# A change to a kernel

A Trainium2 kernel in Tile. Each change is traced through the code before it is run; then its result is given, and at the end why.

## The inputs

From the reference program:

~~~python
D_MODEL = 2048
BATCH = 1
SEQ = 256
DEPTH = 1
GLA_HEADS = 4
GLA_DK = D_MODEL // (2 * GLA_HEADS)
GLA_DV = D_MODEL // GLA_HEADS
GLA_RANK = 16
GLA_TAU = 16.0
GLA_CHUNK = 64
FOX_HEADS = 8
FOX_DH = 128
FOX_BLOCK = 128
D_FF = 5632
CONV_W = 3
PLE_DIM = 256
LN_EPS = 1e-5
RMS_EPS = 1e-6
ALPHA = (2 * DEPTH) ** 0.25
BETA = (8 * DEPTH) ** -0.25
GLA_QK = GLA_HEADS * GLA_DK
GLA_V = GLA_HEADS * GLA_DV
FOX_W = FOX_HEADS * FOX_DH
SPLITS = (GLA_QK, GLA_QK, GLA_V, GLA_V, GLA_RANK,
          FOX_W, FOX_W, FOX_W, FOX_HEADS,
          D_MODEL, D_MODEL)
N_IN = sum(SPLITS)
kernel_name = "hybrid_gla_fox_gated_merge_deepnorm"
_drawn_inputs = setup_inputs
def setup_inputs(seed: int = 0) -> dict:
    key = jax.random.key(seed)
    ks = jax.random.split(key, 24)
    f32 = jnp.float32
    def nrm(k, shape, scale):
        return jax.random.normal(k, shape, f32) * scale
    L = DEPTH
    return {
        "x": nrm(ks[0], (BATCH, SEQ, D_MODEL), 1.0),
        "p": nrm(ks[1], (DEPTH, BATCH, SEQ, PLE_DIM), 1.0),
        "w_in": nrm(ks[2], (L, D_MODEL, N_IN), D_MODEL ** -0.5),
        "w_gla_lr": nrm(ks[3], (L, GLA_RANK, GLA_QK), GLA_RANK ** -0.5),
        "b_gla_lr": nrm(ks[4], (L, GLA_QK), 0.1),
        "gla_norm_g": 1.0 + nrm(ks[5], (L, GLA_DV), 0.02),
        "b_forget": jax.random.uniform(ks[6], (L, FOX_HEADS), f32, 1.0, 5.0),
        "w_branch_gla": nrm(ks[7], (L, GLA_V, D_MODEL), GLA_V ** -0.5),
        "w_branch_fox": nrm(ks[8], (L, FOX_W, D_MODEL), FOX_W ** -0.5),
        "w_out": nrm(ks[9], (L, D_MODEL, D_MODEL), BETA * D_MODEL ** -0.5),
        "ln1_g": 1.0 + nrm(ks[10], (L, D_MODEL), 0.02),
        "ln1_b": nrm(ks[11], (L, D_MODEL), 0.02),
        "w_gate": nrm(ks[12], (L, D_MODEL, D_FF), D_MODEL ** -0.5),
        "w_up": nrm(ks[13], (L, D_MODEL, D_FF), D_MODEL ** -0.5),
        "conv_w": nrm(ks[14], (L, CONV_W, D_FF), CONV_W ** -0.5),
        "conv_b": nrm(ks[15], (L, D_FF), 0.02),
        "w_down": nrm(ks[16], (L, D_FF, D_MODEL), BETA * D_FF ** -0.5),
        "ln2_g": 1.0 + nrm(ks[17], (L, D_MODEL), 0.02),
        "ln2_b": nrm(ks[18], (L, D_MODEL), 0.02),
        "w_ple_gate": nrm(ks[19], (L, D_MODEL, D_MODEL), D_MODEL ** -0.5),
        "w_ple_proj": nrm(ks[20], (L, PLE_DIM, D_MODEL), BETA * PLE_DIM ** -0.5),
    }
def setup_inputs(seed=0):
    import zlib
    import numpy as np
    out = dict(_drawn_inputs(seed))
    spreads = {}
    factors = {'w_gla_lr': 3.426,
     'b_gla_lr': 8.0,
     'gla_norm_g': 8.0,
     'ln1_g': 2.847,
     'ln1_b': 2.868,
     'conv_b': 8.0,
     'ln2_g': 2.95,
     'ln2_b': 2.962}
    for name, (base, spread) in spreads.items():
        noise = np.random.default_rng([zlib.crc32(name.encode()), seed]).standard_normal(out[name].shape)
        drawn = base * np.exp(spread * noise) if base else spread * noise
        out[name] = __import__('jax').numpy.asarray(drawn.astype(out[name].dtype))
    for name, factor in factors.items():
        out[name] = (out[name] * factor).astype(out[name].dtype)
    return out
~~~

## The kernel

This version passes the check below. Parts that the changes do not touch are left out, as marked.

~~~python
from contextlib import ExitStack
import numpy as np
import concourse.bass as bass
import concourse.tile as tile
from concourse import mybir
from concourse._compat import with_exitstack
F32 = mybir.dt.float32
F32R = mybir.dt.float32r
BF16 = mybir.dt.bfloat16
U8 = mybir.dt.uint8
AF = mybir.ActivationFunctionType
ALU = mybir.AluOpType
AX = mybir.AxisListType
PSUM = bass.MemoryType.PSUM
DRAM = bass.MemoryType.DRAM
P = 128
D = 2048
S = 256
DFF = 5632
NF = DFF // P
H = 4
DK = 256
FH = 8
TAU = 16.0
ALPHA = 2 ** 0.25
LN_EPS = 1e-5
RMS_EPS = 1e-6
NEG = -1.0e30
NS = 1048
P_STAT = 5000
P_LN1 = (2000, 2000)
P_LN2 = (4000, 1000)
ZN_DVE = (0,)
AFF_DVE = (0, 2)
LN_ORDER = (1, 0, 3, 2)
GROWS = 96
PAD = 16
LPAD = 24
XSTAT = (*range(32, 64), *range(120, 136), *range(224, 284))
S8W = 2048
DN0 = 224
DNP = (1, 2, 4, 5, 7, 8, 10, 11, 13, 14, 16, 18)
DNW = (DNP, DNP[1:-1])
COMB0 = 6
LATE_LO = (137, 138)
PIN_LO = (270, 271)
WH = 1152
HSTEP = 48
OFF = dict(gq=0, gk=1024, gv=2048, gr=4096, glr=6144, fq=6160, fk=7184, fv=8208,
           ff=9232, ma=9240, mb=11288)
@with_exitstack
def tile_block(ctx: ExitStack, tc: tile.TileContext, wu, xw, wfv, wpp, xT_in, x_in, pT_in, wlr,
               chan, gnorm, lng, ident_in, mask_in, cmask_in, out):
    nc = tc.nc
    cst = ctx.enter_context(tc.tile_pool(name="cst", bufs=1))
    wide = ctx.enter_context(tc.tile_pool(name="wide", bufs=6))
    big = ctx.enter_context(tc.tile_pool(name="big", bufs=15))
    ring = ctx.enter_context(tc.tile_pool(name="ring", bufs=4))
    sm = ctx.enter_context(tc.tile_pool(name="sm", bufs=2))
    early = ctx.enter_context(ExitStack())
    ec = early.enter_context(tc.tile_pool(name="ec", bufs=1))
    pmm = ctx.enter_context(tc.tile_pool(name="pmm", bufs=6, space=PSUM))
    pmx = ctx.enter_context(tc.tile_pool(name="pmx", bufs=2, space=PSUM))
    dr = ctx.enter_context(tc.tile_pool(name="dr", bufs=1, space=DRAM))
    chn = cst.tile([P, chan.shape[1]], F32, name="chn")
    ident = cst.tile([P, P], F32, name="ident")
    mhalf = cst.tile([P, 1], F32, name="mhalf")
    st1 = [cst.tile([P, 4, 6], F32, name=f"st1{t}") for t in range(2)]
    st20 = cst.tile([P, 4, 6], F32, name="st20")
    pad = cst.tile([P, PAD], F32, name="pad")
    def s8(shape, dt=F32, name=None):
        t = big.tile([P, S8W], dt, tag="S8", name=name)
        n = int(np.prod(shape[1:]))
        t = t[:shape[0], :n]
        if len(shape) == 3:
            return t.rearrange("p (a b) -> p a b", b=shape[2])
        if len(shape) == 4:
            return t.rearrange("p (a b c) -> p a b c", b=shape[2], c=shape[3])
        return t
    def w_tile(tag, dt, name, u):
        if tag == "lo":
            return wide.tile([P, 1024], dt, tag=tag, name=name)
        o = 0 if u in XSTAT else HSTEP
        return wide.tile([P, WH], dt, tag=tag, name=name)[:, o:o + 1024]
    def t1(name):
        return sm.tile([P, 256], F32, tag="t1", bufs=6, name=name)
    def t2(name):
        return sm.tile([P, 512], F32, tag="t2", bufs=6, name=name)
    def mmtile(name):
        return pmm.tile([P, 512], F32, tag="mm", name=name)
    def mxtile(name):
        return pmx.tile([P, 512], F32, tag="mx", name=name)
    def copy(o, i, scale=1.0):
        nc.scalar.activation(o, i, AF.Copy, bias=0.0, scale=scale)
    ctx.enter_context(tc.manual_schedule(engines={mybir.EngineType.SP}))
    w0 = wide.tile([P, 1024], F32, tag="lo", name="w0")[:, 0:384]
    nc.scalar.dma_start(w0, xw[256 * P:640 * P].rearrange("(p n) -> p n", n=384))
    tc.keep_in_program_order(nc.scalar.preload_act_table_set("natural_log_exp_and_others"))
    warm = sm.tile([P, 512], BF16, tag="t1", bufs=6, name="warm")
    nc.vector.memset(warm, 0.0)
    pw_ = mmtile("warm_ps")
    for _ in range(8):
# ... lines 103 to 108 left out
    tsd = dr.tile([len(units7), P, 1024], F32, name="tsd")
    def prep_seven(u):
        low = ring.tile([P, 1024], F32, tag="raw", bufs=4, name=f"raw{u}")
        top = s8([P, 1536], name=f"top{u}")
        nc.sync.dma_start(low, wu[u, :, 0:1024])
        nc.sync.dma_start(top[:, 0:1024], tsd[tsi[u]])
        nc.sync.dma_start(top[:, 1024:1536], wu[u, :, 1536:2048])
        his, los, ts = [], [], []
        def split(hi, lo, b):
            copy(hi, b)
            nc.vector.tensor_tensor(lo, b, hi.bitcast(F32), ALU.subtract)
        def sevenths(h, b):
            t = s8([P, 2, 1024], F32R, name=f"ts{u}_{h}")
            split(t[:, 0, :], t[:, 1, :], b)
            ts.insert(0, t)
        for h, b in enumerate((top[:, 1024:1536], low)):
            hi = w_tile("hi", F32R, f"hi{u}_{h}", u)
            lo = w_tile("lo", F32R, f"lo{u}_{h}", u)
            n = b.shape[1]
            his.append(hi)
            los.append(lo)
            if h == 0:
                sums[u](hi[:, 512:1024], lo[:, 512:1024])
            split(hi[:, 0:n], lo[:, 0:n], b)
        pair = low.rearrange("p (a b) -> p a b", b=512)
        nc.vector.tensor_tensor(pair, pair, top[:, 512:1024].unsqueeze(1).broadcast_to([P, 2, 512]),
                                ALU.subtract)
        sevenths(1, top[:, 0:1024])
        sevenths(0, low)
        ready[u] = (his, los, ts)
    def prep():
        u = n_prep[0]
        n_prep[0] += 1
        if u in sums:
            prep_seven(u)
            return
        his, los = [], []
        for h in range(2):
            raw = ring.tile([P, 1024], F32, tag="raw", bufs=4, name=f"raw{u}_{h}")
            nc.sync.dma_start(raw, wu[u, :, h * 1024:(h + 1) * 1024])
            hi = w_tile("hi", F32R, f"hi{u}_{h}", u)
            c = nc.scalar.activation(hi, raw, AF.Copy, bias=0.0, scale=1.0)
            if h == 0 and u > DN0:
                tc.keep_in_program_order(c)
            lo = w_tile("lo", F32R, f"lo{u}_{h}", u)
            def rest(lo=lo, raw=raw, hi=hi):
                return nc.vector.tensor_tensor(lo, raw, hi.bitcast(F32), ALU.subtract)
            if u in LATE_LO:
                later.setdefault(u, []).append(rest)
            elif u in PIN_LO:
                tc.keep_in_program_order(rest())
            else:
                rest()
            his.append(hi)
            los.append(lo)
        ready[u] = (his, los)
    n_used = [0]
    NU = wu.shape[0]
    def unit(ahead=3):
        u = n_used[0]
        n_used[0] += 1
        while n_prep[0] < min(NU, u + ahead):
            prep()
        return ready.pop(u)
    xT = [s8([P, 4, 512], F32R, name=f"xT{g}") for g in range(4)]
    def load_x(g, k0, k1):
        for k in range(k0, k1, 2):
            e = slice(k, k + 2)
            raw = t2("xraw").rearrange("p (k t) -> p k t", t=S)
            nc.sync.dma_start(raw, xT_in[2 * g + k // 2].rearrange("p (k t) -> p k t", t=S))
            copy(xT[g][:, e, 0:256], raw)
            nc.vector.tensor_tensor(xT[g][:, e, 256:512], raw,
                                    xT[g][:, e, 0:256].bitcast(F32), ALU.subtract)
    c_blr, c_bf = 0, 8
    c_g1, c_b1, c_g2, c_b2 = 9, 25, 41, 57
    c_cw = 73
    c_cb = c_cw + 3 * NF
    mask = ec.tile([P, 8, 256], U8, name="mask")
    cmask = ec.tile([P, 256], F32, name="cmask")
    gnb = ec.tile([P, 512], F32, name="gnb")
    reset = ec.tile([P, 256], F32, name="reset")
    ones = ec.tile([P, P], F32R, name="ones")
    gSt = ec.tile([P, 256], F32R, name="gSt")
# ... lines 192 to 195 left out
    def load_consts():
        nc.sync.dma_start(ident, ident_in)
        nc.sync.dma_start(chn, chan)
        nc.sync.dma_start(cmask, cmask_in)
    def load_consts2():
        nc.sync.dma_start(gnb, gnorm.broadcast_to([P, 512]))
        for i in range(2):
            maskf = ring.tile([P, 4, 256], F32, tag="raw", bufs=4, name=f"maskf{i}")
            nc.sync.dma_start(maskf, mask_in[:, 8 * i:8 * i + 8, :].rearrange(
                "p (l t) n -> p l (t n)", t=2))
            nc.gpsimd.tensor_copy(mask[:, 4 * i:4 * i + 4, :], maskf)
    def w_unit(ps, hi, lo, act, kts, first, last, hoff=0):
        n = len(kts)
        for i, kt in enumerate(kts):
            a = act[kt // 4]
            w0 = (hoff + i) * P
            nc.tensor.matmul(ps, lhsT=hi[i // 8 if hoff == 0 else 0][:, w0 % 1024:w0 % 1024 + P],
                             rhs=a[:, kt % 4, :], start=first and i == 0, stop=False)
            nc.tensor.matmul(ps[:, 256:512],
                             lhsT=lo[i // 8 if hoff == 0 else 0][:, w0 % 1024:w0 % 1024 + P],
                             rhs=a[:, kt % 4, 0:256], start=False, stop=last and i == n - 1)
    def w_phase(ps, hi, lo, act, t, kts, part=slice(None)):
        p4 = ps.rearrange("p (s t n) -> p s t n", s=2, t=2)
        for kt in kts[part]:
            a = act[kt // 4][:, kt % 4, :]
            w = slice(kt % 8 * P, kt % 8 * P + P)
            nc.tensor.matmul(p4[:, :, t, :], lhsT=hi[kt // 8][:, w],
                             rhs=a.rearrange("p (s t n) -> p s t n", s=2, t=2)[:, :, t, :],
                             start=t == 0 and kt == kts[0], stop=False)
            if t == 1:
                nc.tensor.matmul(ps[:, 256:512], lhsT=lo[kt // 8][:, w], rhs=a[:, 0:256],
                                 start=False, stop=kt == kts[-1])
    def comb(ps, o, scale=1.0):
        tmp = t1("tmp")
        copy(tmp, ps[:, 256:512], scale)
        a = ps[:, 0:256]
        if len(o.shape) == 3:
            a, tmp = [v.rearrange("p (t n) -> p t n", t=2) for v in (a, tmp)]
        if scale == 1.0:
            nc.vector.tensor_tensor(o, a, tmp, ALU.add)
        else:
            nc.vector.scalar_tensor_tensor(o, a, scale, tmp, ALU.mult, ALU.add)
    def x_mm(banks, w, a, toks, first, last, cs=(0, 1), part=None):
        hi, lo = w
        for t in toks:
            ah = a[:, t * P:t * P + P]
            al = a[:, 256 + t * P:256 + t * P + P]
            for i, (x, v) in enumerate(((ah, hi), (ah, lo), (al, hi))):
                for c in cs:
                    bs = banks[t][c]
                    m = 512 // len(bs)
                    for j in range(len(bs)) if part is None else (part,):
                        o = c * 512 + j * m
                        nc.tensor.matmul(bs[j][:, 0:m], lhsT=x, rhs=v[:, o:o + m],
                                         start=first and i == 0, stop=last and i == 2)
    def seven(banks, ms, w, act, kt, first, last):
        (h0, h1), (l0, l1), ts = w
        a0, a1 = [act[k // 4][:, k % 4, :] for k in (kt, kt + 1)]
# ... lines 254 to 269 left out
    def x_sums(ae, ao, o):
        d = [o[:, i * P:i * P + P] for i in range(4)]
        a11, a21, a12, a22 = ae[:, 0:P], ae[:, P:256], ao[:, 0:P], ao[:, P:256]
        for dst, a, b, op in ((d[0], a21, a22, ALU.add), (d[1], d[0], a11, ALU.subtract),
                              (d[2], a21, a11, ALU.subtract), (d[3], a12, d[1], ALU.subtract)):
            nc.vector.tensor_tensor(dst, a, b, op)
    mixers = []
    def pull(n):
        for _ in range(n):
            while mixers:
                try:
                    next(mixers[0])
                    break
                except StopIteration:
                    mixers.pop(0)
    def x_half(name, act, K, evac, pulls=0, head=0, tail=0, mid=None, done=None, end=None,
               fine=False, ws=(), joined=None):
        ms = []
        banks = [[[mmtile(f"{name}_{t}{c}")] for c in range(2)] for t in range(2)]
        if fine:
            banks[1][1].append(mxtile(f"{name}_11b"))
        n = K // 2
        def mm(i, w, toks, cs=(0, 1), part=None):
            for j in range(2):
                kt = 2 * i + j
                x_mm(banks, (w[0][j], w[1][j]), act[kt // 4][:, kt % 4, :], toks,
                     kt == 0, kt == K - 1, cs, part)
        us = [unit() for _ in range(head)]
        for t in range(2):
            for i, w in enumerate(us):
                mm(i, w, (t,))
        for i in range(head, n - tail):
            if i in ws:
                if i == ws[0]:
                    ms.extend(mmtile(f"{name}m{j}") if j % 2 == 0 else mxtile(f"{name}m{j}")
                              for j in range(4))
                seven(banks, ms, unit(), act, 2 * i, i == ws[0], i == ws[-1])
                if i == ws[-1]:
                    joined(ms)
            else:
                mm(i, unit(), (0, 1))
            pull(pulls)
            if mid is not None and i in mid:
                mid[i]()
        us = [unit() for _ in range(tail)]
        def tail_mm(t, c, i):
            mm(n - tail + i, us[i], (t,), (c,))
            if i == tail - 1:
                evac(t, c, banks[t][c][0])
        if end is not None:
            end(tail_mm)
            return
        for t in range(2):
            for c in range(2):
                bs = banks[t][c]
                for j, ps in enumerate(bs):
                    for i, w in enumerate(us):
                        mm(n - tail + i, w, (t,), (c,), j)
                    if len(bs) == 1:
                        evac(t, c, ps)
                    else:
                        evac(t, c, ps[:, 0:256], (256 * j, 256 * j + 256))
            if done is not None:
                done(t)
    def log_sigmoid(z, o, m, n):
        az = t2("az")
        nc.scalar.activation(az[:m, :n], z, AF.Abs, bias=0.0, scale=1.0)
        nc.scalar.activation(az[:m, :n], az[:m, :n], AF.Exp, bias=0.0, scale=-1.0)
        nc.scalar.activation(az[:m, :n], az[:m, :n], AF.Ln, bias=1.0, scale=1.0)
        nc.vector.scalar_tensor_tensor(o, z, 0.0, az[:m, :n], ALU.min, ALU.subtract)
# ... lines 340 to 342 left out
    def fv_split(hi, lo, raw, e):
        copy(hi[:, e], raw)
        nc.vector.tensor_tensor(lo[:, e], raw, hi[:, e].bitcast(F32), ALU.subtract)
    def fv_places(u, h):
        return s8([P, NS], F32R, name=f"fvhi{u}_{h}"), s8([P, NS], F32R, name=f"fvlo{u}_{h}")
    def fv_prep(u, hs=(0, 1)):
        his, los = [], []
        for h in hs:
            raw = wide.tile([P, WH], F32, tag="hi", name=f"fvraw{u}_{h}")[:, 0:NS]
            hi, lo = fv_places(u, h)
            nc.sync.dma_start(raw, wfv[u, h])
            fv_split(hi, lo, raw, slice(0, NS))
            his.append(hi)
            los.append(lo)
        return his, los
# ... lines 358 to 360 left out
    w1 = wide.tile([P, 1024], F32, tag="lo", name="w1")[:, 0:920]
    nc.sync.dma_start(w1, xw[640 * P:].rearrange("(p n) -> p n", n=920))
    def x_split(k, x):
        xk = xT[0][:, k, :]
        copy(xk[:, 0:256], x)
        nc.vector.tensor_tensor(xk[:, 256:512], x, xk[:, 0:256].bitcast(F32), ALU.subtract)
# ... lines 367 to 376 left out
        hi, lo = fvu[u]
# ... lines 378 to 424 left out
    cd = dr.tile([FH, 256], F32, name="cd")
# ... lines 426 to 434 left out
    zl = sm.tile([FH, 1], F32, tag="zl", bufs=1, name="zl")
# ... lines 436 to 441 left out
    ct = sm.tile([P, 2 * FH], F32, tag="ct", bufs=1, name="ct")
    zc_ = ec.tile([FH, 256], F32, name="zc")
    nc.vector.tensor_copy(zc_, zf[:, :256])
    def fox_columns():
        pct = mxtile("pct")
        for t in range(2):
            nc.tensor.transpose(pct[:, 8 * t:8 * t + FH], zc_[:, t * P:t * P + P],
                                ident[:FH, :FH])
        copy(ct, pct[:, 0:2 * FH])
    gq, gk, gb = [s8([P, H, 512], name=n) for n in ("gq", "gk", "gb")]
    gt = sm.tile([P, H, 2, 1], F32, tag="gt", bufs=1, name="gt")
# ... lines 453 to 475 left out
    def gates_gen():
        for h in range(H):
            gla_gates(h)
            yield
        fox_columns()
    mixers.append(gates_gen())
    ofT = [s8([P, 4, 512], F32R, name=f"ofT{i}") for i in range(2)]
    def fox_gen():
        lgs, sts, ptss = {}, {}, {}
        halves = ((256, 128), (0, 256))
        def logits(h):
# ... lines 487 to 496 left out
            st = sts[h] = sm.tile([P, 8], F32, tag="fst", name="fst")
            nc.vector.tensor_reduce(st[:, 0:1], lg[:, 256:384], AX.X, ALU.max, negate=True)
            nc.vector.tensor_reduce(st[:, 1:2], lg[:, 0:256], AX.X, ALU.max, negate=True)
        def softmax(h):
            lg, st = lgs[h], sts.pop(h)
            for t, (o, n) in enumerate(halves):
                nc.scalar.activation(lg[:, o:o + n], lg[:, o:o + n], AF.Exp,
                                     bias=st[:, t:t + 1], scale=1.0,
                                     accum_out=st[:, 2 + t:3 + t])
            nc.vector.reciprocal(st[:, 4:6], st[:, 2:4])
            for t, (o, n) in enumerate(halves):
                nc.vector.tensor_scalar(lg[:, o:o + n], lg[:, o:o + n], st[:, 4 + t:5 + t],
                                        None, ALU.mult)
        def turn(h):
            lg = lgs.pop(h)
            pt = mxtile(f"pt{h}")
            for i, d in enumerate((1, 2, 0)):
                nc.tensor.transpose(pt[:, d * P:d * P + P], lg[:, i * P:i * P + P], ident)
            pts = ptss[h] = t2("pts")[:, 0:384]
            copy(pts, pt[:, 0:384])
        def values(h):
            pts = ptss.pop(h)
            po = mxtile(f"po{h}")
            nc.tensor.matmul(po[:, 0:256], lhsT=fv[:, 0, h * P:h * P + P], rhs=pts[:, 0:256],
                             start=True, stop=False)
            nc.tensor.matmul(po[:, 128:256], lhsT=fv[:, 1, h * P:h * P + P],
                             rhs=pts[:, 256:384], start=False, stop=True)
            dst = ofT[h // 4][:, h % 4, :]
            copy(dst[:, 0:256], po[:, 0:256])
            nc.vector.tensor_tensor(dst[:, 256:512], po[:, 0:256],
                                    dst[:, 0:256].bitcast(F32), ALU.subtract)
# ... lines 528 to 542 left out
    for nm, dst, sc in (("fq", fq, P ** -0.5), ("fk", fk, 1.0)):
# ... lines 544 to 554 left out
    for nm, dst, sc in (("q", gq, 1.0 / 16.0), ("k", gk, 1.0)):
# ... lines 556 to 568 left out
    def a_gen():
        it = 0
        for h in range(H):
            q, k, b = gq[:, h, :], gk[:, h, :], gb[:, h, :]
            A = at[h] = at_all[:, h, :]
# ... lines 574 to 579 left out
            phl = sm.tile([P, 2, 2, P], F32R, tag="t2", bufs=6, name="phl")
# ... lines 581 to 589 left out
            for lev in range(1, 9):
                L = 1 << lev
# ... lines 592 to 636 left out
    for nh in range(2):
        def ev_v(t, c, ps, nh=nh):
            copy(vg[2 * nh + c][:, 0, t, :], ps)
        x_half(f"gv{nh}", xT, 16, ev_v, pulls=2)
    for nh in range(2):
        def ev_r(t, c, ps, nh=nh):
            th = t2("th")
            nc.scalar.activation(th, ps, AF.Tanh, bias=0.0, scale=0.5)
            nc.vector.scalar_tensor_tensor(th, th, 1.0, ps, ALU.add, ALU.mult)
            nc.vector.scalar_tensor_tensor(vg[2 * nh + c][:, 1, t, :], th, 0.5, gnb,
                                           ALU.mult, ALU.mult)
        x_half(f"gr{nh}", xT, 16, ev_r, pulls=2)
    oT = [None] * H
    def o_gen():
        parts, ogs = {}, {}
        def split(h):
            vs = s8([P, 2, 2, 512], F32R, name=f"vs{h}")
            copy(vs[:, 0], vg[h][:, 0])
            nc.vector.tensor_tensor(vs[:, 1], vg[h][:, 0], vs[:, 0].bitcast(F32), ALU.subtract)
            ah, al = [sm.tile([P, 384], F32R, tag="t2", bufs=6, name=n) for n in ("ath", "atl")]
            copy(ah, at[h])
            nc.vector.tensor_tensor(al, at[h], ah.bitcast(F32), ALU.subtract)
            parts[h] = vs, ah, al
        def product(h):
            vs, ah, al = parts.pop(h)
            for t in range(2):
# ... lines 663 to 669 left out
                st = sm.tile([P, 2], F32, tag="gst", name="gst")
# ... lines 671 to 676 left out
                nc.vector.scalar_tensor_tensor(og, po, st[:, 1:2], vg[h][:, 1, t, :],
                                               ALU.mult, ALU.mult)
        def turn(h):
            oT[h] = s8([P, 4, 512], F32R, name=f"oT{h}")
            for t in range(2):
                og = ogs.pop((h, t))
                pt = mxtile(f"gt{h}_{t}")
                for i in range(4):
                    nc.tensor.transpose(pt[:, i * P:i * P + P], og[:, i * P:i * P + P], ident)
                split_T(pt, oT[h], t)
        for h in range(H):
# ... lines 688 to 693 left out
            yield
    def split_T(pt, dst, t):
        p3 = pt.rearrange("p (k t) -> p k t", t=P)
        hi = dst[:, :, t * P:t * P + P]
        copy(hi, p3)
        nc.vector.tensor_tensor(dst[:, :, 256 + t * P:256 + t * P + P], p3,
                                hi.bitcast(F32), ALU.subtract)
# ... lines 701 to 703 left out
        hi, lo = unit()
# ... lines 705 to 708 left out
        nc.scalar.activation(dst, dst, AF.Tanh, bias=0.0, scale=0.5)
# ... lines 710 to 713 left out
    late = ctx.enter_context(tc.tile_pool(name="late", bufs=1))
    late.tile([P, LPAD], F32, name="lpad")
    mT = [s8([P, 4, 512], F32R, name=f"mT{i}") for i in range(4)]
    fhl = None
    for n in range(16):
        hi, lo = unit()
# ... lines 720 to 724 left out
        j = n % 2
        w_unit(psb, fhl[0][j:j + 1], fhl[1][j:j + 1], ofT, range(8), True, True)
        ya = t1("ya")
        yb = t1("yb")
# ... lines 729 to 735 left out
        dst = mT[n // 4][:, n % 4, :]
        copy(dst[:, 0:256], ya, 0.5)
        nc.vector.scalar_tensor_tensor(dst[:, 256:512], ya, 0.5, dst[:, 0:256].bitcast(F32),
                                       ALU.mult, ALU.subtract)
    x1d = dr.tile([2, P, 2048], F32, name="x1d")
    ppd = dr.tile([2, P, 1024], F32, name="ppd")
    def ln_out(zs, stats, t, act_out, cg, cb, nm, prio):
        z = zs[t]
        mv = sm.tile([P, 8], F32, tag="mv", name="mv")
        with tc.high_priority(P_STAT):
            nc.vector.bn_aggr(mv[:, 0:2], stats[t])
            nc.vector.tensor_scalar(mv[:, 2:3], mv[:, 1:2], LN_EPS, None, ALU.add)
            nc.gpsimd.tensor_tensor(mv[:, 3:4], mv[:, 2:3], mhalf, ALU.pow)
            nc.vector.tensor_scalar(mv[:, 4:5], mv[:, 0:1], -1.0, mv[:, 3:4], ALU.mult, ALU.mult)
        with tc.high_priority(prio):
            for g in range(4):
                zc = z[:, g * 512:g * 512 + 512]
                if g in ZN_DVE:
                    nc.vector.tensor_scalar(zc, zc, mv[:, 0:1], mv[:, 3:4], ALU.subtract,
                                            ALU.mult)
                else:
                    nc.scalar.activation(zc, zc, AF.Identity, scale=mv[:, 3:4], bias=mv[:, 4:5])
                pt = mxtile(f"pt{nm}{t}{g}")
                for i in range(4):
                    nc.tensor.transpose(pt[:, i * P:i * P + P], zc[:, i * P:i * P + P], ident)
                y = t2("lny").rearrange("p (k t) -> p k t", t=P)
                for i in range(4):
                    kt = 4 * g + i
                    gc, bc = chn[:, cg + kt:cg + kt + 1], chn[:, cb + kt:cb + kt + 1]
                    src = pt[:, i * P:i * P + P]
                    if i % 2:
                        nc.scalar.activation(y[:, i, :], src, AF.Identity, scale=gc, bias=bc)
                    else:
                        nc.vector.tensor_scalar(y[:, i, :], src, gc, bc, ALU.mult, ALU.add)
                hi = act_out[g][:, :, t * P:t * P + P]
                copy(hi, y)
                nc.vector.tensor_tensor(act_out[g][:, :, 256 + t * P:256 + t * P + P], y,
                                        hi.bitcast(F32), ALU.subtract)
    def ln_steps(zs, stats, t, act_out, gb_, cg, cb, nm):
        z = zs[t]
        mv = sm.tile([P, 8], F32, tag="mv", name="mv")
        def stat():
            with tc.high_priority(P_STAT):
                nc.vector.bn_aggr(mv[:, 0:2], stats[t])
                nc.vector.tensor_scalar(mv[:, 2:3], mv[:, 1:2], LN_EPS, None, ALU.add)
                nc.gpsimd.tensor_tensor(mv[:, 3:4], mv[:, 2:3], mhalf, ALU.pow)
                nc.vector.tensor_scalar(mv[:, 4:5], mv[:, 0:1], -1.0, mv[:, 3:4],
                                        ALU.mult, ALU.mult)
        def norm(g, keep=lambda ins: None):
            e = slice(g * 512, g * 512 + 512)
            zc = z[:, e]
            with tc.high_priority(P_LN1[t]):
                if g in AFF_DVE:
                    keep(nc.vector.scalar_tensor_tensor(zc, zc, mv[:, 0:1], gb_[0][:, e],
                                                        ALU.subtract, ALU.mult))
                    nc.vector.scalar_tensor_tensor(zc, zc, mv[:, 3:4], gb_[1][:, e],
                                                   ALU.mult, ALU.add)
                else:
                    keep(nc.scalar.activation(zc, zc, AF.Identity, scale=mv[:, 3:4],
                                              bias=mv[:, 4:5]))
        def turn(g):
            zc = z[:, g * 512:g * 512 + 512]
            with tc.high_priority(P_LN1[t]):
                pt = mxtile(f"pt{nm}{t}{g}")
                for i in range(4):
                    nc.tensor.transpose(pt[:, i * P:i * P + P], zc[:, i * P:i * P + P], ident)
                if g in AFF_DVE:
                    split_T(pt, act_out[g], t)
                    return
                y = t2("lny").rearrange("p (k t) -> p k t", t=P)
                for i in range(4):
                    kt = 4 * g + i
                    gc, bc = chn[:, cg + kt:cg + kt + 1], chn[:, cb + kt:cb + kt + 1]
                    src = pt[:, i * P:i * P + P]
                    if i % 2 == 0:
                        nc.scalar.activation(y[:, i, :], src, AF.Identity, scale=gc, bias=bc)
                    else:
                        nc.vector.tensor_scalar(y[:, i, :], src, gc, bc, ALU.mult, ALU.add)
                hi = act_out[g][:, :, t * P:t * P + P]
                copy(hi, y)
                nc.vector.tensor_tensor(act_out[g][:, :, 256 + t * P:256 + t * P + P], y,
                                        hi.bitcast(F32), ALU.subtract)
        return stat, norm, turn
    def residual(name, act, K, zs, stats, mid, done=None, end=None, ws=((), ())):
        for nh in range(2):
            def zp(t, c, nh=nh):
                g = 2 * nh + c
                return zs[t][:, g * 512:g * 512 + 512]
            def ev(t, c, ps, nh=nh, zp=zp):
                zc = zp(t, c)
                with tc.high_priority(P_STAT):
                    if ws[nh]:
                        nc.vector.tensor_tensor(zc, zc, ps, ALU.add)
                    else:
                        nc.vector.scalar_tensor_tensor(zc, zc, ALPHA, ps, ALU.mult, ALU.add)
                    nc.vector.bn_stats(stats[t][:, 2 * nh + c, :], zc)
            def joined(ms, zp=zp):
                p1, p5, p7, p6 = ms
                u = t2("ju")
                def onto(t, c, p):
                    with tc.high_priority(P_STAT):
                        nc.vector.scalar_tensor_tensor(zp(t, c), zp(t, c), ALPHA, p, ALU.mult,
                                                       ALU.add)
                def plus(o, a, p):
                    with tc.high_priority(P_STAT):
                        nc.vector.tensor_tensor(o, a, p, ALU.add)
                with tc.high_priority(P_STAT):
                    tc.keep_in_program_order(nc.scalar.activation(u, p1, AF.Copy, bias=0.0,
                                                                  scale=1.0))
                    tc.keep_in_program_order(nc.vector.scalar_tensor_tensor(
                        zp(0, 0), zp(0, 0), ALPHA, p1, ALU.mult, ALU.add))
                plus(u, u, p6)
                onto(0, 1, u)
                plus(u, u, p7)
                onto(1, 0, u)
                plus(u, u, p5)
                onto(1, 1, u)
                plus(zp(0, 1), zp(0, 1), p5)
            x_half(f"{name}{nh}", act, K, ev, tail=2 if nh == 1 else 0, mid=mid[nh],
                   done=done if nh == 1 else None, end=end if nh == 1 else None, ws=ws[nh],
                   joined=joined)
    def affine(zs, gb_, after, gs=range(4)):
        for t in range(2):
            for g in gs:
                zc = zs[t][:, g * 512:g * 512 + 512]
                for b, op in zip(gb_, (ALU.mult, ALU.add)):
                    tc.keep_in_program_order(nc.vector.tensor_tensor(
                        zc, zc, b[:, g * 512:g * 512 + 512], op))
                    yield
            after(t)
    def load_gain(li):
        gb_ = [s8([P, 2048], name=f"lnb{li}{i}") for i in range(2)]
        for i in range(2):
            nc.sync.dma_start(gb_[i], lng[2 * li + i].broadcast_to([P, 2048]))
        return gb_
    def ple_prep(half):
        w = [s8([P, 2048], F32R, name=f"pw{half}{i}") for i in range(2)]
        pt_ = s8([P, 2, 512], F32R, name=f"pTs{half}")
        pTs = [pt_[:, k, :] for k in range(2)]
        for k in range(2):
            raw = ring.tile([P, 1024], F32, tag="raw", bufs=4, name=f"praw{half}{k}")
            nc.sync.dma_start(raw, wpp[half, :, k * 1024:k * 1024 + 1024])
            o = slice(k * 1024, k * 1024 + 1024)
            copy(w[0][:, o], raw)
            nc.vector.tensor_tensor(w[1][:, o], raw, w[0][:, o].bitcast(F32), ALU.subtract)
        pT = t2("pTr").rearrange("p (k t) -> p k t", t=S)
        nc.sync.dma_start(pT, pT_in)
        for k in range(2):
            copy(pTs[k][:, 0:256], pT[:, k, :])
            nc.vector.tensor_tensor(pTs[k][:, 256:512], pT[:, k, :],
                                    pTs[k][:, 0:256].bitcast(F32), ALU.subtract)
        return w, pTs
    def ple_proj(half, w, pTs):
        banks = [[[mmtile(f"pp{half}{t}{c}")] for c in range(2)] for t in range(2)]
        for k in range(2):
            o = slice(k * 1024, k * 1024 + 1024)
            x_mm(banks, (w[0][:, o], w[1][:, o]), pTs[k], (0, 1), k == 0, k == 1)
        return banks
    z1 = [s8([P, 2048], name=f"z1{t}") for t in range(2)]
    gain = [None, None]
    def mid1(t):
        nc.sync.dma_start(z1[t], x_in[t])
    def mid1g():
        gain[0] = load_gain(0)
    x1T = [s8([P, 4, 512], F32R, name=f"x1T{g}") for g in range(4)]
    pq, first = [], []
    def end1(tail_mm):
        with tc.manual_schedule(engines={mybir.EngineType.PE}):
            pb = [[[mmtile(f"pp0{t}{c}")] for c in range(2)] for t in range(2)]
            ps, us = [], []
            def proj(k, t):
                o = slice(k * 1024, k * 1024 + 1024)
                w, pTs = pq[0]
                x_mm(pb, (w[0][:, o], w[1][:, o]), pTs[k], (t,), k == 0, k == 1)
            def put(t):
                for c in range(2):
                    o = t2("ppo")
                    tc.keep_in_program_order(nc.scalar.activation(
                        o, pb[t][c][0], AF.Copy, bias=0.0, scale=1.0))
                    nc.gpsimd.dma_start(ppd[t, :, c * 512:c * 512 + 512], o)
            kts = [4 * g + i for g in LN_ORDER for i in range(4)]
            def phase0(i):
                us.append(unit(3 - i))
                ps.append(mmtile(("psg0", "psu0", "psg1")[i]))
                w_phase(ps[i], *us[i], x1T, 0, kts)
            def phase1(j):
                for i in range(3):
                    w_phase(ps[i], *us[i], x1T, 1, kts, slice(4 * j, 4 * j + 4))
# ... lines 924 to 926 left out
            G = LN_ORDER
# ... lines 928 to 946 left out
            u1, u2 = LATE_LO
            def low(u, i):
                with tc.high_priority(P_LN1[1]):
                    keep(later[u][i]())
# ... lines 951 to 979 left out
    hT = [None] * 11
    hsd = dr.tile([len(DNP), P, 2, 512], F32, name="hsd")
    before = [None]
    def h_sums(i):
        j = DNP.index(i)
        def load(h, l):
            nc.gpsimd.dma_start(h.bitcast(F32), hsd[j, :, 0, :])
            nc.gpsimd.dma_start(l.bitcast(F32), hsd[j, :, 1, :])
        return load
    for nh in range(2):
        for i in DNW[nh]:
            sums[DN0 + nh * (NF // 2) + i] = h_sums(i)
    def lt(shape, dt, name):
        return late.tile(shape, dt, name=name)
    def gate_up(name):
        if first:
            return first.pop(0)
        hi, lo = unit()
        ps = mmtile(name)
        w_unit(ps, hi, lo, x1T, range(16), True, True)
        return ps
    def combine(u):
        c = s8([P, 2048], name=f"comb{u}")
        nc.sync.dma_start(c[:, 0:1536], wu[u, :, 512:2048])
        yield
        for o in (512, 1024):
            nc.vector.tensor_tensor(c[:, o:o + 512], c[:, o:o + 512], c[:, o - 512:o], ALU.subtract)
        nc.gpsimd.dma_start(tsd[tsi[u]], c[:, 512:1536])
    combs = []
    for n in range(NF):
# ... lines 1010 to 1029 left out
        nc.scalar.activation(y, y, AF.Gelu_apprx_tanh, bias=0.0, scale=1.0)
# ... lines 1031 to 1037 left out
        if n % 2 == 1 and n // 2 in DNP:
            sf = t2("hs")
            x_sums(before[0], y, sf)
            for i, nm in enumerate(("hsh", "hsl")):
                sp = sm.tile([P, 512], F32R, tag="t2", bufs=6, name=nm)
# ... lines 1043 to 1045 left out
                else:
                    nc.vector.tensor_tensor(sp, sf, sh.bitcast(F32), ALU.subtract)
                nc.gpsimd.dma_start(hsd[DNP.index(n // 2), :, i, :], sp.bitcast(F32))
        before[0] = y
        if n >= 4:
            pull(1)
    z2 = [s8([P, 2048], name=f"z2{t}") for t in range(2)]
    st2 = [st20, sm.tile([P, 4, 6], F32, tag="st2", bufs=1, name="st21")]
    def mid2(t):
        nc.sync.dma_start(z2[t], x1d[t])
    def mid2a():
        gain[1] = load_gain(1)
    def mid2b():
        pq.append(ple_prep(1))
    x2T = [s8([P, 4, 512], F32R, name=f"x2T{g}") for g in range(4)]
    pb, pq = [], []
    def done2(t):
        if t == 1:
            pb.extend(ple_proj(1, *pq[0]))
        ln_out(z2, st2, t, x2T, c_g2, c_b2, "l2", P_LN2[t])
    residual("dn", hT, NF, z2, st2, ({16: lambda: mid2(0), 17: lambda: mid2(1)}, {8: mid2a, NF // 2 - 5: mid2b}), done2, ws=DNW)
    pp = [s8([P, 2, 1024], name=f"ppk{i}") for i in range(2)]
    for t in range(2):
        for c in range(2):
            copy(pp[1][:, t, c * 512:c * 512 + 512], pb[t][c][0])
    mixers.append(affine(z2, gain[1], lambda t: None))
    def mid3():
        for t in range(2):
            nc.sync.dma_start(pp[0][:, t, :], ppd[t])
    for nh in range(2):
        def ev_o(t, c, ps, ab=(0, 512), nh=nh):
            th = t2("tho")
            r = t2("res")
            e = slice(*ab)
            w = slice(c * 512 + ab[0], c * 512 + ab[1])
            o = slice(nh * 1024 + w.start, nh * 1024 + w.stop)
            nc.scalar.activation(th[:, e], ps, AF.Tanh, bias=0.0, scale=0.5)
            nc.vector.scalar_tensor_tensor(th[:, e], th[:, e], 1.0, pp[nh][:, t, w],
                                           ALU.add, ALU.mult)
            nc.vector.scalar_tensor_tensor(r[:, e], th[:, e], 0.5, z2[t][:, o],
                                           ALU.mult, ALU.add)
            nc.sync.dma_start(out[t, :, o], r[:, e])
        x_half(f"pg{nh}", x2T, 16, ev_o, pulls=3, head=2 if nh == 0 else 0,
               tail=2 if nh == 1 else 0, mid={4: mid3} if nh == 0 else None,
               fine=nh == 1)
    assert n_used[0] == NU, (n_used[0], NU)
def _wst(w):
    k, n = w.shape
    kt, nt = k // P, n // P
    per = 2048 // (kt * P)
    a = w.reshape(kt, P, nt // per, per, P).transpose(2, 1, 3, 0, 4)
    return a.reshape(nt // per, P, 2048)
def _xst(w):
    k, n = w.shape
    a = w.reshape(k // 256, 2, P, n // 1024, 1024).transpose(3, 0, 2, 1, 4)
    return a.reshape((k // 256) * (n // 1024), P, 2048)
def _swap(a, ps):
    a = a.reshape(-1, P, 4, 512)
    for n in ps:
        a[n] = a[n][:, [2, 0, 1, 3]]
    return a.reshape(-1, P, 2048)
def _fold(a):
    return np.concatenate([a[:P], a[P:][::-1]], 0)
def _chan(v):
    return v.reshape(-1, P).T
def _layout(i):
# ... lines 1112 to 1139 left out
    for lev in range(1, 8):
        L = 1 << lev
# ... lines 1142 to 1153 left out
def kernel(**inputs):
# ... lines 1155 to 1160 left out
    for name, a in host.items():
        a = np.ascontiguousarray(a)
        arrays[f"in_{name}_dram"] = a
        args.append(nc.dram_tensor(f"in_{name}_dram", a.shape, mybir.dt.from_np(a.dtype),
                                   kind="ExternalInput").ap())
    o = nc.dram_tensor("out_0_dram", (2, P, D), F32, kind="ExternalOutput").ap()
# ... lines 1167 to 1171 left out
~~~

## The check

Each version is built for the chip and then run in the instruction-level simulator with its race detector on. The run must end, and the outputs must be finite and agree with the reference within bounds. A version can fail by a data race, a semaphore race, a deadlock, NaN or inf, wrong values, a read of memory that it has not written, or a refusal by the build. The simulator fills memory that was never written with NaN and refuses most reads of bytes that still belong to an earlier tile. Tile gives a tile its slot at its first write; tiles of one tag take their slots in the order in which the code first writes them, while other ready work may be reordered; a deadlock over slots is found when the kernel is built.

## Change 1, to the kernel above

~~~diff
--- before.py
+++ after.py
@@ -43,6 +43,7 @@
 DNW = (DNP, DNP[1:-1])
 COMB0 = 6
 LATE_LO = (137, 138)
+APART = (269, 270)
 PIN_LO = (270, 271)
 WH = 1152
 HSTEP = 48
@@ -136,24 +137,30 @@
         sevenths(1, top[:, 0:1024])
         sevenths(0, low)
         ready[u] = (his, los, ts)
-    def prep():
+    def prep(later_lo=False):
         u = n_prep[0]
         n_prep[0] += 1
         if u in sums:
             prep_seven(u)
             return
-        his, los = [], []
+        his, los, rests = [], [], []
         for h in range(2):
             raw = ring.tile([P, 1024], F32, tag="raw", bufs=4, name=f"raw{u}_{h}")
             nc.sync.dma_start(raw, wu[u, :, h * 1024:(h + 1) * 1024])
-            hi = w_tile("hi", F32R, f"hi{u}_{h}", u)
+            if u in APART:
+                both = s8([P, 2, 1024], F32R, name=f"hl{u}_{h}")
+                hi, lo = both[:, 0, :], both[:, 1, :]
+            else:
+                hi = w_tile("hi", F32R, f"hi{u}_{h}", u)
+                lo = w_tile("lo", F32R, f"lo{u}_{h}", u)
             c = nc.scalar.activation(hi, raw, AF.Copy, bias=0.0, scale=1.0)
             if h == 0 and u > DN0:
                 tc.keep_in_program_order(c)
-            lo = w_tile("lo", F32R, f"lo{u}_{h}", u)
             def rest(lo=lo, raw=raw, hi=hi):
                 return nc.vector.tensor_tensor(lo, raw, hi.bitcast(F32), ALU.subtract)
-            if u in LATE_LO:
+            if later_lo:
+                rests.append(rest)
+            elif u in LATE_LO:
                 later.setdefault(u, []).append(rest)
             elif u in PIN_LO:
                 tc.keep_in_program_order(rest())
@@ -162,6 +169,7 @@
             his.append(hi)
             los.append(lo)
         ready[u] = (his, los)
+        return rests
     n_used = [0]
     NU = wu.shape[0]
     def unit(ahead=3):
@@ -283,7 +291,7 @@
                 except StopIteration:
                     mixers.pop(0)
     def x_half(name, act, K, evac, pulls=0, head=0, tail=0, mid=None, done=None, end=None,
-               fine=False, ws=(), joined=None):
+               fine=False, ws=(), joined=None, begin=None):
         ms = []
         banks = [[[mmtile(f"{name}_{t}{c}")] for c in range(2)] for t in range(2)]
         if fine:
@@ -294,10 +302,9 @@
                 kt = 2 * i + j
                 x_mm(banks, (w[0][j], w[1][j]), act[kt // 4][:, kt % 4, :], toks,
                      kt == 0, kt == K - 1, cs, part)
-        us = [unit() for _ in range(head)]
-        for t in range(2):
-            for i, w in enumerate(us):
-                mm(i, w, (t,))
+        us = [unit(2) for _ in range(head)]
+        if begin is not None:
+            begin(lambda i, t: mm(i, us[i], (t,)))
         for i in range(head, n - tail):
             if i in ws:
                 if i == ws[0]:
@@ -739,38 +746,45 @@
                                        ALU.mult, ALU.subtract)
     x1d = dr.tile([2, P, 2048], F32, name="x1d")
     ppd = dr.tile([2, P, 1024], F32, name="ppd")
-    def ln_out(zs, stats, t, act_out, cg, cb, nm, prio):
+    def ln_parts(zs, stats, t, act_out, cg, cb, nm):
         z = zs[t]
         mv = sm.tile([P, 8], F32, tag="mv", name="mv")
-        with tc.high_priority(P_STAT):
+        pts, ys = {}, {}
+        def stat0():
             nc.vector.bn_aggr(mv[:, 0:2], stats[t])
             nc.vector.tensor_scalar(mv[:, 2:3], mv[:, 1:2], LN_EPS, None, ALU.add)
             nc.gpsimd.tensor_tensor(mv[:, 3:4], mv[:, 2:3], mhalf, ALU.pow)
+        def stat1():
             nc.vector.tensor_scalar(mv[:, 4:5], mv[:, 0:1], -1.0, mv[:, 3:4], ALU.mult, ALU.mult)
-        with tc.high_priority(prio):
-            for g in range(4):
-                zc = z[:, g * 512:g * 512 + 512]
-                if g in ZN_DVE:
-                    nc.vector.tensor_scalar(zc, zc, mv[:, 0:1], mv[:, 3:4], ALU.subtract,
-                                            ALU.mult)
+        def norm(g):
+            zc = z[:, g * 512:g * 512 + 512]
+            if g in ZN_DVE:
+                nc.vector.tensor_scalar(zc, zc, mv[:, 0:1], mv[:, 3:4], ALU.subtract, ALU.mult)
+            else:
+                nc.scalar.activation(zc, zc, AF.Identity, scale=mv[:, 3:4], bias=mv[:, 4:5])
+        def turn(g):
+            pts[g] = mxtile(f"pt{nm}{t}{g}")
+            for i in range(4):
+                o = g * 512 + i * P
+                nc.tensor.transpose(pts[g][:, i * P:i * P + P], z[:, o:o + P], ident)
+        def scale(g, half):
+            if g not in ys:
+                ys[g] = t2("lny").rearrange("p (k t) -> p k t", t=P)
+            for i in range(half, 4, 2):
+                kt = 4 * g + i
+                gc, bc = chn[:, cg + kt:cg + kt + 1], chn[:, cb + kt:cb + kt + 1]
+                src = pts[g][:, i * P:i * P + P]
+                if half:
+                    nc.scalar.activation(ys[g][:, i, :], src, AF.Identity, scale=gc, bias=bc)
                 else:
-                    nc.scalar.activation(zc, zc, AF.Identity, scale=mv[:, 3:4], bias=mv[:, 4:5])
-                pt = mxtile(f"pt{nm}{t}{g}")
-                for i in range(4):
-                    nc.tensor.transpose(pt[:, i * P:i * P + P], zc[:, i * P:i * P + P], ident)
-                y = t2("lny").rearrange("p (k t) -> p k t", t=P)
-                for i in range(4):
-                    kt = 4 * g + i
-                    gc, bc = chn[:, cg + kt:cg + kt + 1], chn[:, cb + kt:cb + kt + 1]
-                    src = pt[:, i * P:i * P + P]
-                    if i % 2:
-                        nc.scalar.activation(y[:, i, :], src, AF.Identity, scale=gc, bias=bc)
-                    else:
-                        nc.vector.tensor_scalar(y[:, i, :], src, gc, bc, ALU.mult, ALU.add)
-                hi = act_out[g][:, :, t * P:t * P + P]
-                copy(hi, y)
-                nc.vector.tensor_tensor(act_out[g][:, :, 256 + t * P:256 + t * P + P], y,
-                                        hi.bitcast(F32), ALU.subtract)
+                    nc.vector.tensor_scalar(ys[g][:, i, :], src, gc, bc, ALU.mult, ALU.add)
+        def high(g):
+            copy(act_out[g][:, :, t * P:t * P + P], ys[g])
+        def low(g):
+            hi = act_out[g][:, :, t * P:t * P + P]
+            nc.vector.tensor_tensor(act_out[g][:, :, 256 + t * P:256 + t * P + P], ys[g],
+                                    hi.bitcast(F32), ALU.subtract)
+        return stat0, stat1, norm, turn, scale, high, low
     def ln_steps(zs, stats, t, act_out, gb_, cg, cb, nm):
         z = zs[t]
         mv = sm.tile([P, 8], F32, tag="mv", name="mv")
@@ -885,12 +899,6 @@
             nc.vector.tensor_tensor(pTs[k][:, 256:512], pT[:, k, :],
                                     pTs[k][:, 0:256].bitcast(F32), ALU.subtract)
         return w, pTs
-    def ple_proj(half, w, pTs):
-        banks = [[[mmtile(f"pp{half}{t}{c}")] for c in range(2)] for t in range(2)]
-        for k in range(2):
-            o = slice(k * 1024, k * 1024 + 1024)
-            x_mm(banks, (w[0][:, o], w[1][:, o]), pTs[k], (0, 1), k == 0, k == 1)
-        return banks
     z1 = [s8([P, 2048], name=f"z1{t}") for t in range(2)]
     gain = [None, None]
     def mid1(t):
@@ -1059,15 +1067,84 @@
         pq.append(ple_prep(1))
     x2T = [s8([P, 4, 512], F32R, name=f"x2T{g}") for g in range(4)]
     pb, pq = [], []
-    def done2(t):
-        if t == 1:
-            pb.extend(ple_proj(1, *pq[0]))
-        ln_out(z2, st2, t, x2T, c_g2, c_b2, "l2", P_LN2[t])
-    residual("dn", hT, NF, z2, st2, ({16: lambda: mid2(0), 17: lambda: mid2(1)}, {8: mid2a, NF // 2 - 5: mid2b}), done2, ws=DNW)
+    border = ExitStack()
+    parts = []
     pp = [s8([P, 2, 1024], name=f"ppk{i}") for i in range(2)]
-    for t in range(2):
+    def end2(tail_mm):
+        E = mybir.EngineType
+        border.enter_context(tc.manual_schedule(engines={E.PE, E.Activation, E.DVE}))
+        parts.extend(ln_parts(z2, st2, t, x2T, c_g2, c_b2, "l2") for t in range(2))
+        stat0, stat0b, norm0, turn0, scale0, high0, low0 = parts[0]
+        stat1, stat1b, norm1, turn1, scale1, high1, low1 = parts[1]
+        for i in range(2):
+            tail_mm(0, 0, i)
+        rests = prep(True)
+        rests[0]()
+        for i in range(2):
+            tail_mm(0, 1, i)
+        stat0()
+        stat0b()
+        for g in range(4):
+            norm0(g)
+        for i in range(2):
+            tail_mm(1, 0, i)
+        rests[1]()
+        for i in range(2):
+            tail_mm(1, 1, i)
+        w, pTs = pq[0]
+        pb.extend([[mmtile(f"pp1{t}{c}")] for c in range(2)] for t in range(2))
+        def proj(k, t):
+            o = slice(k * 1024, k * 1024 + 1024)
+            x_mm(pb, (w[0][:, o], w[1][:, o]), pTs[k], (t,), k == 0, k == 1)
+        turn0(0)
+        proj(0, 0)
+        scale0(0, 1)
+        scale0(0, 0)
+        high0(0)
+        stat1()
+        low0(0)
+        stat1b()
+        norm1(0)
+        turn0(1)
+        proj(0, 1)
+        scale0(1, 1)
+        scale0(1, 0)
+        high0(1)
+        norm1(1)
+        turn0(2)
+        proj(1, 0)
+        scale0(2, 1)
+        scale0(2, 0)
+        high0(2)
+        norm1(2)
+        low0(1)
+        turn0(3)
+        proj(1, 1)
+        scale0(3, 1)
+        scale0(3, 0)
+        high0(3)
+        norm1(3)
+        low0(2)
+        low0(3)
+    def put(t):
         for c in range(2):
             copy(pp[1][:, t, c * 512:c * 512 + 512], pb[t][c][0])
+    def begin3(mm):
+        stat, statb, norm, turn, scale, high, low = parts[1]
+        for g, (i, t) in enumerate(((0, 0), (1, 0), (0, 1), (1, 1))):
+            if g < 2:
+                put(g)
+            turn(g)
+            scale(g, 1)
+            scale(g, 0)
+            high(g)
+            if g > 0:
+                low(g - 1)
+            if g == 3:
+                low(g)
+            mm(i, t)
+        border.close()
+    residual("dn", hT, NF, z2, st2, ({16: lambda: mid2(0), 17: lambda: mid2(1)}, {8: mid2a, NF // 2 - 5: mid2b}), end=end2, ws=DNW)
     mixers.append(affine(z2, gain[1], lambda t: None))
     def mid3():
         for t in range(2):
@@ -1087,7 +1164,7 @@
             nc.sync.dma_start(out[t, :, o], r[:, e])
         x_half(f"pg{nh}", x2T, 16, ev_o, pulls=3, head=2 if nh == 0 else 0,
                tail=2 if nh == 1 else 0, mid={4: mid3} if nh == 0 else None,
-               fine=nh == 1)
+               fine=nh == 1, begin=begin3 if nh == 0 else None)
     assert n_used[0] == NU, (n_used[0], NU)
 def _wst(w):
     k, n = w.shape
~~~

### Trace

1. The hunks in order:
   - `APART = (269, 270)` is a new constant.
   - `prep(later_lo=False)` puts units 269 and 270 in S8 tiles `hl{u}_{h}` of [P,2,1024] F32R instead of tags "hi" and "lo". It can also return the `rest` closures.
   - `x_half` gains `begin`. Head units come from `unit(2)`, and the head matmuls move into `begin`.
   - `ln_out` becomes `ln_parts`, seven closures over `mv`, `pts` (tag mx) and `ys` (tag t2).
   - `ple_proj` goes.
   - `done2` becomes `end2`, with a manual schedule on PE, Activation and DVE held by `border`. `put` and `begin3` are new, and `begin3` closes `border`.
   - `residual("dn", …)` passes `end=end2`. The call for pg0 passes `begin=begin3`.

2. Unit numbers. `DN0` = 224 and each down half has 22 units, so these are 224..267. The two pg halves take 8 each, 268..283, which agrees with `range(224, 284)`. In dn1, n = 22 and tail = 2, so the tail units are 266 and 267. `unit()` for 266 prepares up to 268. For 267 it prepares 269, leaving `n_prep` = 270. `prep(True)` in `end2` therefore prepares 270. In pg0, `unit(2)` for 268 asks for 270 and for 269 asks for 271; `n_prep` is already 271, so nothing is prepared. Then i = 2 calls `unit()` for 270, which prepares 271 and 272 after `border.close()`. Does any unit lose its low part? For 270 both closures are called, `rests[0]()` and `rests[1]()`. Unit 269 goes through `rest()`. The final assertion on `n_used` still sees 284. The numbering is consistent.

3. Tags "hi" and "lo", 6 slots each. Units 266, 267 and 268 hold all six while the tail runs. Units 269 and 270 are outside these tags, and 271 takes the slots of 266, whose last reader is `tail_mm(1, 1, 0)`, before any matmul that needs 271. The earlier `w_tile("lo")` call moves no slot, because a slot is given at first write.

4. S8 has 15 slots; can it run out inside a fixed order? After i = 19 of dn1, `hT[0..9]` are finished, as are the last sevenths (i = 16). Live: z2 2, gain[1] 2, ple_prep 3 (w twice, `pt_`) = 7. `hl269` makes 9 and `hl270` 11. `x2T[0..2]` make 14. `x2T[3]`, first written by `high0(3)`, is the fifteenth. The count is then exactly 15.

5. `pp[1]` is first written by `put(0)`, after `x2T[3]`. It needs a slot from w or `pt_`, released by `proj(1, 1)`. On PE that stands ahead of everything in `begin3`, and it waits only on `pb[1]` banks and on `turn0(3)`. `turn0(3)` needs `norm0(3)` and the mx slot of `turn0(1)`, released by `scale0(1, ·)`. Neither depends on `put`. `pp[0]` takes another of the three freed slots. No cycle over S8.

6. PSUM pool pmm, 6 banks. The dn1 banks hold 4, so `proj(0, 0)` takes the two others, once the `ms` tiles of the sevenths are read. `proj(0, 1)` takes two dn banks, released by `ev` on DVE, issued in the code before `scale0`. Then pb holds 4, and `mm(0, 0)` in `begin3` takes the last two for pg0 t = 0. `mm(0, 1)` at g = 2 needs two more. `put(0)` and `put(1)` stand at g = 0 and g = 1 on Activation, ahead of that point, and free all of pb. Creation order in `pb.extend` is t, c, and `x_mm` first writes t = 0 c = 0,1, then t = 1. Each tile is one 512-column bank with its own start on i == 0, so no group clears another's bits.

7. Pool pmx, 2 slots. turn0(0) A, turn0(1) B, turn0(2) A, turn0(3) B, then turn1 from A again. Each reuse needs `scale` of two turns earlier on both engines. The code puts `scale0(0, 1)` and `scale0(0, 0)` before `turn0(2)`, and `scale0(2, ·)` before `turn1(0)`. Closed.

8. Is every half of x2T written before it is read? For t = 0: `high0(0..3)` and `low0(0)`, `low0(1)`, `low0(2)`, `low0(3)` all occur in `end2`. For t = 1: `high(0..3)`; `low(0)` at g = 1, `low(1)` at g = 2, `low(2)` and then `low(3)` at g = 3. Head units 268 and 269 use kt 0..3, so only `x2T[0]`. `mm(0, 0)` and `mm(1, 0)` read t = 0. `mm(0, 1)` at g = 2 follows `high(0)` and `low(0)` of t = 1. All writes precede their reads in the code, so Tile sees true dependencies.

9. Statistics. `stat0()` follows `tail_mm(0, 0, 1)` and `tail_mm(0, 1, 1)`, which write groups 2 and 3 of `stats[0]`; groups 0 and 1 come from dn0. `stat1()` follows all four tails. `mv` has two buffers, one per t. GpSimd reads SBUF only, and `stat1b` waits for its power result. `norm1(0..3)` occur in `end2`, before `turn(g)` in `begin3`. The affine generator is appended later and pulled only after i = 2, so its in-place writes to z2 follow the transposes. `norm`, `scale`, `high` and `low` keep the formulas of `ln_out`.

10. Cycles between fixed queues. On DVE: `scale0(0, 0)`, `stat1`, `low0(0)`, `stat1b`. `low0(0)` waits for `high0(0)` on Activation, which waits only for `scale0(0, 0)`. A wait for data always points backwards in the code, so only slot waits could close a cycle. Those for S8, mm and mx were traced above. For tag t2, `ys` lives from `scale` to `low`: at most `ys0[1..3]` plus a few of t = 1, under six. For ring "raw", raw270_0 and raw270_1 reuse the slots of raw268, read by free instructions with no later dependency.

11. Contexts. `border` opens in `end2`, called from `x_half` outside any `with`. The `high_priority` blocks inside `ev` close before `border.close()`, so nesting holds. A manual schedule inside the SP one also occurs in `end1`. One combination is new: `tc.keep_in_program_order(c)` for u = 270 runs while Activation is already manual. It asks for an order on that engine. The printed code does not show whether the builder objects.

12. Removed names. `ple_proj` and `ln_out` have no printed caller left. `end1` has its own `proj`, and its partly left-out lines cannot be checked. The outer `parts` does not meet the `parts` of `o_gen`, which is local there. `pb` and `pq` are assigned before `residual` runs. Operands are legal: the `hl` slices are [P,1024] F32R, the same form as `t[:, 0, :]` in `sevenths`, and their producers write them as F32R. GpSimd touches no PSUM.

13. Weighing. No fault was found. The riskiest new access is the first write of `x2T[3]` by `high0(3)`, which takes the last of the 15 S8 slots. It is closed by the count of step 4, which reaches exactly 15. What remains is how the builder treats a kept instruction on a manual engine. The forecast is that the version passes.

Verdict before the run: it passes the check (chance of passing: 83 in 100).

### Result

The version passed the check. It also gave the right result on a Trainium2 chip.

## Why change 1 passed

A near version read memory that it had not written, or went out of bounds:

~~~text
RuntimeError: Attempt to read data for sbuf tensor lny_14834 (id: 2327) accessed memory that's potentially conflicting with
  - hsl_12333 (line 1051, id: 1900)
~~~

From that version to this one:

~~~diff
--- before.py
+++ after.py
@@ -45,5 +45,4 @@
 LATE_LO = (137, 138)
 APART = (269, 270)
-PIN = ()
 PIN_LO = (270, 271)
 WH = 1152
@@ -1071,4 +1070,5 @@
     border = ExitStack()
     parts = []
+    pp = [s8([P, 2, 1024], name=f"ppk{i}") for i in range(2)]
     def end2(tail_mm):
         E = mybir.EngineType
@@ -1100,6 +1100,6 @@
         proj(0, 0)
         scale0(0, 1)
+        scale0(0, 0)
         high0(0)
-        scale0(0, 0)
         stat1()
         low0(0)
@@ -1109,20 +1109,20 @@
         proj(0, 1)
         scale0(1, 1)
+        scale0(1, 0)
         high0(1)
         norm1(1)
-        scale0(1, 0)
         turn0(2)
         proj(1, 0)
         scale0(2, 1)
+        scale0(2, 0)
         high0(2)
         norm1(2)
-        scale0(2, 0)
         low0(1)
         turn0(3)
         proj(1, 1)
         scale0(3, 1)
+        scale0(3, 0)
         high0(3)
         norm1(3)
-        scale0(3, 0)
         low0(2)
         low0(3)
@@ -1137,6 +1137,6 @@
             turn(g)
             scale(g, 1)
+            scale(g, 0)
             high(g)
-            scale(g, 0)
             if g > 0:
                 low(g - 1)
@@ -1146,5 +1146,4 @@
         border.close()
     residual("dn", hT, NF, z2, st2, ({16: lambda: mid2(0), 17: lambda: mid2(1)}, {8: mid2a, NF // 2 - 5: mid2b}), end=end2, ws=DNW)
-    pp = [s8([P, 2, 1024], name=f"ppk{i}") for i in range(2)]
     mixers.append(affine(z2, gain[1], lambda t: None))
     def mid3():
~~~

The most delicate place is the hand-over of `ys[g]` inside the new split of `ln_out`. `scale(g, 1)` writes blocks i = 1 and 3 on Activation, and `scale(g, 0)` writes i = 0 and 2 on DVE. `high(g)` then runs `copy(act_out[g][:, :, t * P:t * P + P], ys[g])`, which reads all four blocks. This version calls both scales before `high` at all eight places: `scale0(0, 0)` to `scale0(3, 0)` in `end2`, and `scale(g, 0)` for each g in `begin3`.

The near version called `high` between the two scales. Tile takes dependencies from the order of the code, so the copy had no producer for blocks 0 and 2. The `lny` tile had its slot from `scale(g, 1)`, but those 256 columns still held the slot's former owner. `hsl` is also allocated from `sm` under tag "t2", which is why the message pairs `lny_14834` with `hsl_12333`. The reader is likely `high0(0)`; the message does not name the instruction.

The rule comes from the message and the stated check: most reads of bytes that still belong to an earlier tile are refused. A slot obtained by a partial write does not cover the rest. The removal of `PIN` and the move of `pp` do not bear on it, since a slot comes at first write. The chip result of the near version is not run.

The trace in hindsight. The forecast was right, but no step asked whether `ys[g]` is complete when `high(g)` reads it. Step 8 made that check for x2T only.

False words: step 10, `high0(0)` "waits only for `scale0(0, 0)`": the copy reads all of `ys[0]`, so it also needs `scale0(0, 1)`. Step 10, raw268 "read by free instructions": `if h == 0 and u > DN0` keeps the copy of raw268_0 in program order. Step 5, `proj(1, 1)` "waits only on `pb[1]` banks and on `turn0(3)`": it also reads w and `pTs[1]`, and its banks are held since `proj(0, 1)`.

The counts of steps 2 and 6 hold on recount. The pass settles step 11's doubt about a kept instruction on a manual engine. Step 12 left `end1`'s unprinted lines open.

To carry over. When a block is cut into closures and reordered by hand, check for each tile filled in parts by two engines that every part's write is called before the first read of the whole tile.
